# A change to a kernel

A Trainium2 kernel in raw Bass. Each change is traced through the code before it is run; then its result is given, and at the end why.

## The inputs

From the reference program:

~~~python
D_MODEL = 1024
BATCH = 1
SEQ = 256
DEPTH = 2
GRID_W = 64
CTX_LEN = 256
N_MIXERS = 3
N_MOD = 9
D_FF = 2816
MACARON_W = 0.5
NORM_EPS = 1e-6
NEG_INF = -1e9
DA_HEADS = 8
DA_HEAD_DIM = 64
DA_Q_BLOCK = 128
ROPE_BASE = 10000.0
ROPE_PAIRS = DA_HEAD_DIM // 4
NA_HEADS = 16
NA_HEAD_DIM = D_MODEL // NA_HEADS
NA_ROWS = 8
NA_COLS = 16
RW_HEAD = 64
RW_HEADS = D_MODEL // RW_HEAD
RW_DECAY_LORA = 64
RW_AAA_LORA = 64
RW_GATE_LORA = 160
RW_LN_EPS = 64e-5
RMS_EPS = 1e-6
Q_BLOCK = 128
MLA_HEADS = 4
MLA_NOPE = 64
MLA_ROPE = 32
MLA_V = 64
MLA_Q_LORA = 256
MLA_KV_LORA = 128
MLA_WIDTH = MLA_HEADS * MLA_V
ROPE_THETA = 10000.0
GDN_HEADS = 4
GDN_DK = 128
GDN_DV = 128
GDN_CONV = 4
GDN_CHUNK = 64
GDN_WIDTH = GDN_HEADS * GDN_DV
MOBA_HEADS = 4
MOBA_DH = 64
MOBA_BLOCK = 256
MOBA_TOPK = 3
MOBA_WIDTH = MOBA_HEADS * MOBA_DH
T5_BUCKETS = 32
T5_MAX_DIST = 2048
MIX_WIDTH = MLA_WIDTH + GDN_WIDTH + MOBA_WIDTH
IN_COLS = sum(IN_SIZES)
_drawn_inputs = setup_inputs
def setup_inputs(seed=0):
    out = dict(first_inputs(seed))
    for name, value in second_inputs(seed + 1).items():
        if name != "x":
            out[name + "_2"] = value
    return out
def setup_inputs(seed=0):
    import zlib
    import numpy as np
    out = dict(_drawn_inputs(seed))
    spreads = {}
    factors = {'da_subln_g': 3.15,
     'na_rpb': 5.884,
     'norm_w_2': 6.126,
     'mla_q_norm_2': 8.0,
     'mla_kv_norm_2': 8.0,
     'gdn_norm_w_2': 8.0,
     't5_table_2': 3.663,
     'final_norm_w_2': 2.808}
    for name, (base, spread) in spreads.items():
        noise = np.random.default_rng([zlib.crc32(name.encode()), seed]).standard_normal(out[name].shape)
        drawn = base * np.exp(spread * noise) if base else spread * noise
        out[name] = __import__('jax').numpy.asarray(drawn.astype(out[name].dtype))
    for name, factor in factors.items():
        out[name] = (out[name] * factor).astype(out[name].dtype)
    return out
~~~

## The kernel

This version passes the check below. Parts that the changes do not touch are left out, as marked.

~~~python
from contextlib import ExitStack, contextmanager
import numpy as np
import concourse.bass as bass
from concourse import mybir
F32 = mybir.dt.float32
F32R = mybir.dt.float32r
ALU = mybir.AluOpType
ACT = mybir.ActivationFunctionType
AX = mybir.AxisListType
P = 128
D = 1024
DC = D // P
CTX, SEQ = 256, 256
T = CTX + SEQ
# ... lines 15 to 17 left out
F = 2816
# ... lines 19 to 39 left out
LEVELS = 7
CONV = 4
TAB = 384
# ... lines 43 to 69 left out
    tok = np.arange(SEQ)
# ... lines 71 to 121 left out
        self.first, self.count, self.turn = first, count, None
    def take(self):
        bank = self.first + self.n % self.count
        free = self.n // self.count
        if self.turn is not None:
            free = self.turn + free
        return bank, self.up(), free
# ... lines 129 to 131 left out
        before = [t.n for t, _ in tallies]
# ... lines 133 to 144 left out
def build(nc, A, out, const, tab_dram, rows_dram):
    with ExitStack() as ctx:
        def sb(name, shape):
            return ctx.enter_context(nc.sbuf_tensor(name, shape, F32))
        def sem(name):
            return ctx.enter_context(nc.semaphore(name))
        banks = ctx.enter_context(nc.psum_tensor("banks", [P, 8, 512], F32))
        psum = [banks[:, b, :] for b in range(8)]
# ... lines 153 to 175 left out
        with nc.sbuf_tensor("ada_buf", [P, 768 + DC * ADA_N], F32) as ada_buf:
# ... lines 177 to 190 left out
        tline = probn[0:5, 0, 0:TAB]
# ... lines 192 to 251 left out
        Xm, XT, Ym, LmT = [uv[:, j, :, a:a + P] for j in range(2) for a in (0, P)]
# ... lines 253 to 284 left out
        ada_full = sem("ada_full")
        fill_in = [sem(f"fill_in{j}") for j in range(2)]
        ada_rows = sem("ada_rows")
# ... lines 288 to 318 left out
        line_ready = sem("line_ready")
# ... lines 320 to 343 left out
        hb_free = [sem(f"hb_free{b}") for b in range(8)]
        hw_full = sem("hw_full")
        hg_full = sem("hg_full")
# ... lines 347 to 367 left out
        low_ready = sem("low_ready")
        ym_ready = sem("ym_ready")
# ... lines 370 to 375 stand in the diff
        lat_ready = sem("lat_ready")
# ... lines 377 to 434 left out
        HY_PE_BANKS = steps("""
# ... lines 436 to 454 stand in the diff
            Re.0 C.5 Re.1 C.7 Re.2 C.6 Re.3 St.1 Re.4 Di.1.1 C.4 Re.5 C.3 Di.1.0 Re.6 Sc.1.0 Sc.1.1 St.0 Ga Re.7
            Di.0.0 Gb Di.0.1 Sc.0.0 Cu Cb.1 Cb.0 Ms Re.8 Md.1 Md.0 KK.0 Me.1 Sc.0.1 TL.0 Xa.0 Re.9 Lm.1.0 Xt.0 QK.0
            Lm.2.0 KK.1 QK.1 Me.0 Mp TL.1 Xa.1 P.1.0 C.8 Lm.1.1 Lm.3.0 Xt.1 P.2.0 Lm.2.1 Re.10 P.1.1 Lm.4.0 Re.11
            Lm.3.1 Dv Mr.1 P.3.0 P.2.1 Mr.0 Lm.5.0 Re.12 Lm.4.1 P.4.0 As.0 As.1 Dq At.0 P.3.1 At.1 As.2 As.3 Lm.5.1
            Lm.6.0 At.2 P.5.0 At.3 Y.0 P.4.1 Y.2 Y.1 P.6.0 Lm.6.1 Y.3 P.5.1 Re.13 Re.14 P.6.1 As.4 F.4 At.4 As.5
            As.6 At.5 Y.4 At.6 Fz As.7 Fs Y.5 At.7 Fd.0 Fd.1 Y.6 V.0 Fc.0 Fc.1 V.2 Y.7 V.4 V.6 Rc Oe.0 Re.16 Oe.1
            Re.17 Ss.1 Oe.2 Re.18 Ss.2 Oe.3""")]
# ... lines 462 to 467 stand in the diff
            plan, uses, full = {}, [0] * 8, dict.fromkeys("wg", 0)
            def take(key, kind, taken, counted=1):
                full[kind] += counted
                plan[key] = (taken, [uses[b] for b in taken], full[kind])
                for b in taken:
                    uses[b] += 1
# ... lines 474 to 493 left out
        HP, HB_USES = hy_products()
        FIN_BANKS = ((0, 1), (7, 2))
        HY_DIAGS = [tok for tok in HY_DVE if tok[0] in ("Di", "Md", "Fd")]
        HY_STATS = [tok for tok in HY_DVE if tok[0] in ("St", "Ms", "Fs")]
        def hy_diag(tok):
            a = {"Di": lambda g, p: (8 * g + 4 * p, 4), "Md": lambda p: (16 + 2 * p, 2), "Fd": lambda p: (24 + 4 * p, 4)}[tok[0]](*tok[1:])
            return (*a, diags[HY_DIAGS.index(tok) % 2])
        HALF_W = STAT_W // 2
        TAIL = (FC - F0) * P
        STAGES = ["ffn00", "da", "ffn01", "ffn10", "na", "ffn11", "hy0", "hy1"]
# ... lines 504 to 510 stand in the diff
        DA_LEAD, DA_REST = 30, 32
# ... lines 512 to 517 left out
        def da_rot(n):
            g, i = da_unit(n)
            first = 4 if g == 0 else 2
# ... lines 521 to 526 left out
            def take(key, bank=None, counted=1):
                nonlocal full, turn
                full += counted
                if bank is None:
                    bank = turn % 2
                    turn += 1
                plan[key] = (bank, uses[bank], full)
                uses[bank] += 1
# ... lines 535 to 551 left out
        GA, GA_USES = da_products()
# ... lines 553 to 571 left out
        NG, NG_USES = na_products()
# ... lines 573 to 584 left out
        for st in run:
# ... lines 586 to 595 left out
        def _(sp):
# ... lines 597 to 611 left out
            def stream(n, parts):
# ... lines 613 to 617 left out
                if nblk.n == 0:
# ... lines 619 to 625 left out
                    first = 1
                else:
                    first = 0
# ... lines 629 to 730 left out
        def _(pe):
            gemm, small, opsum = Banks(0, 4), Banks(4, 2), Banks(6, 2)
# ... lines 733 to 748 left out
            def ada_turn(o=psum[7]):
                n = tl["adat"].now()
                tl["adat"].up()
                pe.wait_ge(ada_rows, n + 1)
                if not isinstance(n, int) or n:
                    pe.wait_ge(ada_added, n)
                nc.tensor.transpose(o[:, 0:P], adarow, ident).then_inc(ada_turned, 1)
            def ada_columns(o=psum[6]):
                n = tl["ada"].now()
                tl["ada"].up()
                pe.wait_ge(ada_summed, tl["summed"].up())
                pe.wait_ge(ada_rows, n)
                for st_ in range(2):
                    for j in range(4):
                        ins = mm(o[32 * j:32 * j + 32, 0:P], pick[:, st_, :], ada_sum[:, st_, j * P:j * P + P],
                                 start=(st_ == 0), stop=(st_ == 1))
                ins.then_inc(ada_full, 1)
# ... lines 766 to 858 left out
            def postnorm(st, c0):
# ... lines 860 to 887 left out
                o, turned = (psum[0], psum[1]) if to in ("da", "na") else (psum[6], psum[7])
# ... lines 889 to 923 left out
                return [x[(slice(None), *at)] for x in pair]
# ... lines 925 to 941 stand in the diff
            def da_heads():
# ... lines 943 to 946 left out
                def ga(*key):
                    slot, before, _ = GA[key]
# ... lines 949 to 956 left out
                pe.wait_ge(ada_rows, tl["ada"].n)
                pe.wait_ge(ada_added, tl["ada"].n - 1)
# ... lines 959 to 1043 left out
            def na_heads():
# ... lines 1045 to 1048 left out
                def unit_bank(m):
                    slot, before, _ = NG["unit", m]
# ... lines 1051 to 1061 left out
                for m in NA_STEPS:
                    g, i = da_unit(m)
                    n, j = divmod(m, 2)
                    if m == NA_TURN:
                        slot, before, _ = NG["turn", m]
# ... lines 1067 to 1130 left out
            def hybrid(l):
# ... lines 1132 to 1139 left out
                def take(*key):
                    taken, uses, _ = HP[(l, *key)]
                    for b, n in zip(taken, uses):
                        if n:
                            pe.wait_ge(hb_free[b], n)
                    return psum[taken[0]]
                def four(o, pairs):
                    for h in range(GH):
                        parts = pairs(h)
                        for k, (a, b) in enumerate(parts):
                            ins = mm(o[:, h * P:h * P + P], a, b, start=(k == 0), stop=(k == len(parts) - 1))
                    ins.then_inc(hg_full, 1)
                def turned(o, src):
                    for h in range(GH):
                        ins = nc.tensor.transpose(o[:, h * P:h * P + P], src(h), ident)
                    ins.then_inc(hg_full, 1)
                for tok in HY_PE:
# ... lines 1157 to 1205 left out
                    elif kind == "Gt":
                        pe.wait_ge(we_done, count(l, HY_ACT, "We", 11))
# ... lines 1208 to 1212 left out
                    elif kind == "St":
                        g = at_[0]
                        pe.wait_ge(silu_set, last(l, HY_ACT, ("S", 3 + 2 * g), ("S", 4 + 2 * g)))
# ... lines 1216 to 1221 left out
                    elif kind in ("Di", "Fd"):
                        _, _, d = hy_diag(tok)
                        pe.wait_ge(hd_ready, l * len(HY_DIAGS) + HY_DIAGS.index(tok) + 1)
                        o = take(*tok)
                        mm(o, ones, d, start=True, stop=True).then_inc(hg_full, 1)
                    elif kind == "T":
                        src, t = at_
                        if src == 4:
                            pe.wait_ge(qk_ready, last(l, HY_DVE, ("Sc", 1, 0), ("Sc", 1, 1)))
                        else:
                            pe.wait_ge(silu_set, last(l, HY_ACT, ("S", 7), ("S", 8)))
# ... lines 1233 to 1241 left out
                    elif kind == "KK":
                        t = at_[0]
                        pe.wait_ge(qk_ready, last(l, HY_DVE, ("Sc", 1, 0), ("Sc", 1, 1)))
                        four(take(*tok), lambda h: [(cvo[:, 4 + h, t * P:t * P + P], cvo[:, 4 + h, t * P:t * P + P])])
                    elif kind == "QK":
                        t = at_[0]
                        pe.wait_ge(qk_ready, last(l, HY_DVE, ("Sc", 0, 0), ("Sc", 0, 1), ("Sc", 1, 0), ("Sc", 1, 1)))
                        four(take(*tok), lambda h: [(cvo[:, 4 + h, t * P:t * P + P], cvo[:, h, t * P:t * P + P])])
                    elif kind == "TL":
                        t = at_[0]
                        pe.wait_ge(low_ready, count(l, HY_DVE, "KK", t))
                        turned(take(*tok), lambda h: LT[:, 4 * t + h, :])
                    elif kind == "TY":
                        t = at_[0]
                        pe.wait_ge(ym_ready, count(l, HY_DVE, "TL", t))
                        turned(take(*tok), lambda h: Ym[:, 4 * t + h, :])
                    elif kind == "L":
                        m, t = at_
# ... lines 1260 to 1266 stand in the diff
                        m, t = at_
                        pe.wait_ge(y_ready, count(l, HY_ACT, "L", m, t))
# ... lines 1269 to 1284 stand in the diff
                            pe.wait_ge(f_ready, count(l, HY_ACT, "F", 1))
                            four(take(*tok), lambda h: [(ktok[:, h, :], Um[:, h, :])])
                        elif i == 3:
                            pe.wait_ge(f_ready, count(l, HY_ACT, "F", 1))
                            pe.wait_ge(at_ready, count(l, HY_DVE, "QK", 0))
                            four(take(*tok), lambda h: [(Um[:, h, :], ATm[:, h, :])])
                        elif i == 4:
# ... lines 1292 to 1298 stand in the diff
                            pe.wait_ge(f_ready, count(l, HY_ACT, "F", 5))
                            pe.wait_ge(q_ready, l + 1)
                            pe.wait_ge(at_ready, count(l, HY_DVE, "QK", 1))
                            four(take(*tok), lambda h: [(S1[:, h, :], qg[:, h, :]), (Um[:, 4 + h, :], ATm[:, 4 + h, :])])
                    elif kind == "Fs":
                        pe.wait_ge(f_ready, count(l, HY_ACT, "F", 6))
# ... lines 1305 to 1310 left out
                    elif kind == "Ms":
                        pe.wait_ge(we_done, last(l, HY_ACT, ("We", 0), ("We", 1)))
# ... lines 1313 to 1320 left out
                    elif kind == "Md":
                        _, _, d = hy_diag(tok)
                        pe.wait_ge(hd_ready, l * len(HY_DIAGS) + HY_DIAGS.index(tok) + 1)
                        o = take(*tok)
                        mm(o[:, 0:SEQ], ones, d[:, 0:SEQ], start=True, stop=True).then_inc(hg_full, 1)
                    elif kind == "Mq":
                        p = at_[0]
                        pe.wait_ge(mla_in, 32 * (l + 1))
                        pe.wait_ge(lat_ready, count(l, HY_DVE, "Me", 0))
# ... lines 1330 to 1336 left out
                    elif kind == "Mk":
                        p = at_[0]
                        pe.wait_ge(mla_in, 32 * (l + 1))
                        pe.wait_ge(lat_ready, count(l, HY_DVE, "Me", 1))
# ... lines 1341 to 1346 left out
                    elif kind == "Mv":
                        t = at_[0]
                        pe.wait_ge(mla_in, 32 * (l + 1))
                        pe.wait_ge(lat_ready, count(l, HY_DVE, "Me", 1))
                        o = take(*tok)
                        mm(o, ckv[:, t * P:t * P + P], wukv[:, :], start=True, stop=True).then_inc(hg_full, 1)
                    elif kind == "Mr":
                        p = at_[0]
                        pe.wait_ge(mq_ready, count(l, HY_ACT, "Mq", p))
# ... lines 1356 to 1358 left out
                    elif kind == "Mp":
                        pe.wait_ge(we_done, count(l, HY_ACT, "We", 1))
                        pe.wait_ge(mk_ready, count(l, HY_ACT, "Mk", 0))
# ... lines 1362 to 1393 left out
                    elif kind == "Av":
                        i = at_[0]
                        it, t = items[i], items[i]["tile"]
                        if i < 4:
                            pe.wait_ge(mv_ready, last(l, HY_ACT, *[("Mv", kt) for kt in range(t + 1)]))
                        else:
                            pe.wait_ge(we_done, count(l, HY_ACT, "We", 14))
                        pe.wait_ge(hprobT_ready, count(l, HY_ACT, "At", i))
# ... lines 1402 to 1407 left out
                    elif kind == "O":
                        b, j = at_
                        cols = slice(j * P, j * P + P)
                        if b == 0:
# ... lines 1412 to 1414 left out
                            pe.wait_ge(u_ready, u0 + DC + count(0, HY_DVE, "V", 2 * j))
# ... lines 1416 to 1441 left out
            for k in range(DC):
# ... lines 1443 to 1448 left out
                b, _, _ = gemm.take()
# ... lines 1450 to 1459 left out
            ada_turn()
            head_mul(1)
            ada_turn()
            for st in run:
                c0, streams = shape_of(st)
                if st.startswith("ffn"):
                    u0 = tl["u"].n
# ... lines 1467 to 1473 stand in the diff
                                if st == run[0]:
# ... lines 1475 to 1483 left out
                                w, all_in = by_halves()
# ... lines 1485 to 1497 stand in the diff
                        if part == 0:
                            gates(True, carries)
                        if c0:
                            gates(False, carries, True)
                        with repeat(pe, kc // 2 - (part == 0) - (c0 > 0), (gemm, 4), (tl["w"], 2), *ada) as i:
                            gates(False, carries)
                        if st == run[0] and part == 1:
# ... lines 1505 to 1508 left out
                            mm(o[0:5, 0:TAB], t5w[:, :], c("hot")[0:33, :], start=True, stop=True).then_inc(small_full, 1)
# ... lines 1510 to 1527 left out
            def final_turn(b):
                pe.wait_ge(fin_in, b + 1)
                for t in range(2):
                    bank_ = FIN_BANKS[b // 2][t]
                    if b % 2 == 0:
                        pe.wait_ge(hb_free[bank_], HB_USES[bank_])
# ... lines 1534 to 1545 left out
        def _(act):
            gemm, small = Banks(0, 4), Banks(4, 2)
# ... lines 1548 to 1550 left out
            def do(ins, *signals):
                ins.then_inc(act_step, 1)
                act.wait_ge(act_step, own.up())
                for s in signals:
                    act.sem_inc(s, 1)
            A_ = nc.scalar.activation
            def product(pool=None):
                pool = pool or gemm
                b, full, _ = pool.take()
                act.wait_ge(gemm_full if pool is gemm else small_full, full)
                return psum[b], (gemm_free if pool is gemm else small_free)[b - pool.first]
            def ada_load(n, i, h):
                l, c = divmod(n, N_MOD * D // ADA_N)
                ks = slice(ADA_KS[h][0], ADA_KS[h][-1] + 1)
                cols = slice(c * ADA_N, (c + 1) * ADA_N) if i is None else bass.ds(i * ADA_N + c * ADA_N, ADA_N)
                act.dma_start(adaw[ADA_HEAD - 1][:, ks, :], ada_cols[l][:, ks, cols]).then_inc(ada_half[h], 16)
            def fill_load(st, js):
                for j in js:
                    l, c = divmod(tl["ada"].n + j, N_MOD * D // ADA_N)
                    for dst, k0, k1 in fill_parts(st, j):
                        act.dma_start(dst, ada_cols[l][:, k0:k1, c * ADA_N:(c + 1) * ADA_N]).then_inc(fill_in[j], 16)
            def fill_bank(to):
                return psum[0] if to in ("da", "na") else psum[6]
            def ada_out(o=psum[6], *free):
                n = tl["ada"].now()
                tl["ada"].up()
                act.wait_ge(ada_full, n + 1)
                if not isinstance(n, int) or n:
                    act.wait_ge(ada_turned, n)
                do(A_(adarow, o[:, 0:P], ACT.Copy), ada_rows, *free)
# ... lines 1581 to 1640 left out
            def da_heads():
# ... lines 1642 to 1645 left out
                for n in DA_STEPS:
# ... lines 1647 to 1656 left out
                    if i is not None:
                        slot, _, full = GA["unit", n]
# ... lines 1659 to 1691 left out
            def na_heads():
                negm0, probn0, pv0 = tl["negm"].n, tl["probn"].n, tl["pv"].n
                for m in NA_STEPS:
# ... lines 1695 to 1704 left out
                    if i is not None:
                        slot, _, full = NG["unit", m]
# ... lines 1707 to 1736 left out
            def hybrid(l):
# ... lines 1738 to 1742 left out
                def product(full_sem, *key):
                    taken, _, full = HP[(l, *key)]
                    act.wait_ge(full_sem, full)
                    return psum[taken[0]], hb_free[taken[0]]
                def by_head(o):
                    return o.rearrange("p (a n) -> p a n", n=P)
                for tok in HY_ACT:
# ... lines 1750 to 1758 left out
                    elif kind == "We":
# ... lines 1760 to 1774 left out
                        elif n == 1:
                            do(A_(ckv, o[:, 0:SEQ], ACT.Copy), free)
                            act.wait_ge(hg_full, HP[l, "St", 0][2])
# ... lines 1778 to 1786 left out
                    elif kind == "S":
                        n = at_[0]
                        act.wait_ge(conv_done, count(l, HY_DVE, "C", n))
# ... lines 1790 to 1805 left out
                    elif kind == "T":
                        src, t = at_
                        if src == 4:
                            act.wait_ge(conv_done, last(l, HY_DVE, ("C", 3), ("C", 4)))
                        o, free = product(hg_full, *tok)
                        do(A_(ktok if src == 4 else vtk[:, 4 * t:4 * t + 4, :], by_head(o), ACT.Copy), free, kv_turned)
                    elif kind == "De":
                        t = at_[0]
                        act.wait_ge(decay_in, count(l, HY_DVE, "Cb", t))
# ... lines 1815 to 1822 left out
                    elif kind == "TY":
                        t = at_[0]
                        o, free = product(hg_full, *tok)
                        do(A_(LT[:, 4 * t:4 * t + 4, :], by_head(o), ACT.Copy), free, lowT_ready)
                    elif kind == "L":
# ... lines 1828 to 1833 stand in the diff
                        o, free = product(hg_full, *tok)
                        if i < 6:
                            do(A_(dst, by_head(o), ACT.Copy), free, f_ready)
                        else:
                            do(A_(dst, by_head(o), ACT.Copy), free)
                            do(A_(hsq[:, 0:4, :], oraw, ACT.Square), f_ready)
                    elif kind == "Mq":
# ... lines 1841 to 1854 left out
                    elif kind == "As":
                        i = at_[0]
                        b, nk = i % 2, items[i]["nk"]
                        act.wait_ge(peak_ready, count(l, HY_DVE, "As", i))
                        if i >= 2:
                            act.wait_ge(hg_full, HP[l, "At", i - 2][2])
# ... lines 1861 to 1864 left out
                    elif kind == "At":
                        i = at_[0]
                        nt = items[i]["tile"] + 1
                        if i >= 2:
                            act.wait_ge(hg_full, HP[l, "Av", i - 2][2])
# ... lines 1870 to 1882 left out
                    elif kind == "U":
                        k = at_[0]
                        act.wait_ge(hw_full, HP[l, "W", HY_BLOCKS[-1]][2])
                        if k == 0:
                            act.wait_ge(y_taken, last(l, HY_DVE, *[("Y", i) for i in range(4)]))
                        elif k == 6:
                            act.wait_ge(y_taken, last(l, HY_DVE, *[("Y", i) for i in range(4, 8)]))
                        else:
                            act.wait_ge(y_scaled, count(l, HY_DVE, "Fc", k // 2 - 1))
                        A_(uR[:, 0, k:k + 2, CTX:T], yc[:, k:k + 2, :], ACT.Copy).then_inc(uh_ready, 1)
# ... lines 1893 to 1925 left out
            def head_shift():
                shift(0, 0, [0, 1], range(4))
                lead_next()
                for n in range(2):
                    ada_out()
                shift(0, 0, [0, 1], range(4, DC))
            for st in run:
                c0, streams = shape_of(st)
                if st in SUB:
                    l, sub = SUB[st]
                    if st == run[0]:
# ... lines 1937 to 1949 stand in the diff
                    for part, kc in enumerate((F0, FC - F0)):
                        carries = st in ADA_STAGES
                        ada, n0 = [(tl["ada"], 1)] if carries else [], tl["ada"].n
                        alone = [c0 > 0 and part == 0, c0 > 0]
                        def gate_pair(i, first, last):
                            for s in range(2):
                                o, _ = product()
# ... lines 1957 to 1970 left out
                        with repeat(act, kc // 2 - sum(alone), (gemm, 4), (own, 6 + len(ada)), (tl["g"], 2), (tl["gm"], 2),
                                    (tl["w0"], 32), (tl["w1"], 32), (tl["split"], 2), *ada) as i:
                            for s in range(2):
                                o, _ = product()
# ... lines 1975 to 1977 left out
                                gemm.up()
                                lead(s)
# ... lines 1980 to 1989 stand in the diff
                            fill_load(st, [0])
                        if part == 0:
                            for b in range(DC):
                                o, free = product()
                                do(A_(yT[:, b:b + 1, c0:T], o[:, 0:w].rearrange(one, a=1), ACT.Copy), free)
# ... lines 1995 to 1998 left out
                    for k in range(DC):
# ... lines 2000 to 2006 stand in the diff
                        if k < DC - 1:
# ... lines 2008 to 2049 left out
        def _(pool):
# ... lines 2051 to 2078 left out
        def _(dve):
            gemm, small = Banks(0, 4), Banks(4, 2)
# ... lines 2081 to 2084 left out
            def do(ins, *signals):
                ins.then_inc(vec_step, 1)
                dve.wait_ge(vec_step, own.up())
                for s in signals:
                    dve.sem_inc(s, 1)
            def product(pool=None):
                pool = pool or gemm
                b, full, _ = pool.take()
                dve.wait_ge(gemm_full if pool is gemm else small_full, full)
                return psum[b], (gemm_free if pool is gemm else small_free)[b - pool.first]
            def ada_add(o=psum[7], *free):
                n = tl["ada"].now()
                tl["ada"].up()
                dve.wait_ge(ada_turned, n + 1)
                if isinstance(n, int) and n < ADA_HEAD:
                    n = HEAD_PIECE[n]
                m = mods[:, 4 * n:4 * n + 4, :] if isinstance(n, int) else mods[:, bass.ds(n * 4, 4), :]
                do(V.tensor_tensor(m, m, o[:, 0:P].rearrange("p (a n) -> p a n", n=32)[:, :, 0:2], ALU.add),
                   ada_added, *free)
            made = [0, 0]
            def ada_partial(h):
                if h == 0:
                    dve.wait_ge(ada_full, tl["ada"].now() + 1)
                dve.wait_ge(ada_half[h], tl["landed0" if h == 0 else "landed1"].up(16))
                for k in ADA_KS[h]:
                    for s in range(2):
                        total, w, by = ada_sum[:, s, :], adak[ADA_HEAD - 1][k], sc[:, k, s:s + 1]
                        if k == 0:
                            ins = V.tensor_scalar(total, w, by, None, ALU.mult)
                        else:
                            dve.wait_ge(vec_step, made[s])
                            ins = stt(total, w, by, total, ALU.mult, ALU.add)
                        ins.then_inc(vec_step, 1)
                        made[s] = own.up()
                if h:
                    dve.wait_ge(vec_step, made[1])
                    dve.sem_inc(ada_summed, 1)
# ... lines 2122 to 2228 left out
            def residual(st, c0, streams, chunk, to):
# ... lines 2230 to 2277 left out
                first, x, root = stat[:, 0, 24:24 + nt], stat[:, 0, 20:20 + nt], stat[:, 1, 0:nt]
# ... lines 2279 to 2346 left out
            def da_heads():
                items = list(da_items())
                exp0, pv0 = tl["exp"].n, tl["pv"].n
                for n in DA_STEPS:
# ... lines 2351 to 2368 left out
                    if h is not None:
                        slot, _, full = GA["spread", h]
# ... lines 2371 to 2380 left out
                    if i is not None:
                        if i >= 4:
                            slot, _, full = GA["unit", n]
# ... lines 2384 to 2386 left out
                        if j is not None:
                            slot, _, full = GA["rot", n]
# ... lines 2389 to 2396 left out
                    if h is not None:
                        slot, _, full = GA["stats", h]
# ... lines 2399 to 2412 left out
            def na_heads():
# ... lines 2414 to 2436 left out
                for m in NA_STEPS:
# ... lines 2438 to 2461 left out
                    if i is not None:
                        if i >= 4:
                            slot, _, full = NG["unit", m]
# ... lines 2465 to 2481 left out
            def hybrid(l):
# ... lines 2483 to 2493 left out
                def product(full_sem, *key):
                    taken, _, full = HP[(l, *key)]
                    dve.wait_ge(full_sem, full)
                    return psum[taken[0]], hb_free[taken[0]]
                def by_head(o):
                    return o.rearrange("p (a n) -> p a n", n=P)
# ... lines 2500 to 2511 left out
                for tok in HY_DVE:
# ... lines 2513 to 2570 left out
                    elif kind == "KK":
                        t = at_[0]
                        dve.wait_ge(decay_set, count(l, HY_ACT, "De", t))
# ... lines 2574 to 2577 left out
                    elif kind == "QK":
                        t = at_[0]
                        dve.wait_ge(decay_set, count(l, HY_ACT, "De", t))
# ... lines 2581 to 2601 left out
                    elif kind == "Xt":
                        a = slice(4 * at_[0], 4 * at_[0] + 4)
                        dve.wait_ge(lowT_ready, count(l, HY_ACT, "TY", at_[0]))
                        do(V.tensor_tensor(XT[:, a, :], LT[:, a, :], level(0), ALU.mult))
                        do(stt(XT[:, a, :], XT[:, a, :], -1.0, rep(ident, GH), ALU.mult, ALU.add), xt0_ready)
                    elif kind == "Lm":
                        m, t = at_
                        a = slice(4 * t, 4 * t + 4)
                        if m == 1:
                            dve.wait_ge(lowT_ready, count(l, HY_ACT, "TY", t))
                        else:
                            dve.wait_ge(hg_full, HP[l, "L", m - 1, t][2])
                        do(V.tensor_tensor(LmT[:, a, :], LT[:, a, :], level(m), ALU.mult), lm_ready)
# ... lines 2615 to 2628 stand in the diff
                        do(V.tensor_tensor(x, by_head(o), wide(gs[:, 13, 4:8], P), ALU.mult), free)
                        do(V.tensor_tensor(x, x, vtk[:, 4:8, :], ALU.add), r_ready)
# ... lines 2631 to 2633 left out
                    elif kind == "Fz":
                        dve.wait_ge(f_ready, count(l, HY_ACT, "F", 6))
                        dve.wait_ge(we_done, count(l, HY_ACT, "We", 9))
                        x = oraw[:, 0:2, :]
                        do(stt(x, x, vec[:, 1, V_GN + l:V_GN + l + 1], gz[:, 0:2, :]))
                    elif kind == "Fc":
# ... lines 2640 to 2644 left out
                        else:
                            do(stt(x, x, vec[:, 1, V_GN + l:V_GN + l + 1], two(o)), free)
                            dve.wait_ge(we_done, count(l, HY_ACT, "We", 10))
# ... lines 2648 to 2673 left out
                    elif kind == "As":
                        i = at_[0]
                        b, nk = i % 2, items[i]["nk"]
                        o, _ = product(hg_full, *tok)
                        do(V.reduce_max(negm[:, b, 1, :], two(o)[:, :, 0:nk], AX.X, negate=True), peak_ready)
                    elif kind == "At":
                        i = at_[0]
                        b, nk = i % 2, items[i]["nk"]
                        dve.wait_ge(hexp_ready, count(l, HY_ACT, "As", i))
# ... lines 2683 to 2686 left out
                    elif kind == "Y":
# ... lines 2688 to 2690 left out
                        dve.wait_ge(we_done, count(l, HY_ACT, "We", 2 if k < 2 else 15))
# ... lines 2692 to 2743 left out
            for k in range(DC):
                o, _ = product()
# ... lines 2746 to 2765 left out
            for st in run:
# ... lines 2767 to 2770 left out
                if st.startswith("ffn"):
# ... lines 2772 to 2774 left out
                    for part, kc in enumerate((F0, FC - F0)):
                        carries = st in ADA_STAGES
                        ada = [(tl["ada"], 1), (tl["landed0"], 16), (tl["landed1"], 16)] if carries else []
                        alone = [c0 > 0 and part == 0, c0 > 0]
                        def gate_pair(i, first, last):
                            for s in range(2):
                                _, free_a = product()
# ... lines 2782 to 2791 left out
                                do(V.tensor_tensor(gR[:, 1, k:k + 1, c0:T], half[:, s:s + 1, 0:w],
                                                   gR[:, 0, k:k + 1, c0:T].bitcast(F32), ALU.subtract), g_ready)
                            if last:
                                rest_next()
                        if alone[0]:
                            gate_pair(0, True, False)
# ... lines 2798 to 2807 stand in the diff
                                do(V.tensor_tensor(half[:, s, 0:w], half[:, s, 0:w], o[:, 0:w], ALU.mult),
                                   free_a, free_b, gm_ready)
                                rest(s)
                                dve.wait_ge(gh_ready, tl["gh"].up())
# ... lines 2812 to 2817 stand in the diff
                            for b in range(DC):
                                gemm.up()
                                if c0 and b == DC - 2:
                                    rest_halves()
# ... lines 2822 to 2830 stand in the diff
                    elif st == "ffn01":
                        for sb_ in range(2):
# ... lines 2833 to 2837 left out
                        coef_out(1, 2)
                    if st in ADA_STAGES:
# ... lines 2840 to 2845 stand in the diff
                        do(V.tensor_tensor(yT[:, k, c0:T], yT[:, k, c0:T], o[:, 0:w], ALU.add), free, y_added)
                    residual(st, c0, streams, add, to)
                elif st in ("da", "na"):
                    if st == "da":
                        dve.wait_ge(line_out, 16)
                        dve.wait_ge(lam_exp, 2)
                        do(V.tensor_tensor(lams[:, 4:5], lams[:, 3:4], lams[:, 2:3], ALU.subtract))
# ... lines 2853 to 2894 left out
~~~

## The check

Each version is built for the chip and then run in the instruction-level simulator with its race detector on. The run must end, and the outputs must be finite and agree with the reference within bounds. A version can fail by a data race, a semaphore race, a deadlock, NaN or inf, wrong values, a read of memory that it has not written, or a refusal by the build. The simulator fills memory that was never written with NaN and refuses most reads of bytes that still belong to an earlier tile.

## Change 1, to the kernel above

~~~diff
--- before.py
+++ after.py
@@ -370,6 +370,7 @@
         lowT_ready = sem("lowT_ready")
         x_ready = sem("x_ready")
         xt_ready = sem("xt_ready")
+        xt_turned = sem("xt_turned")
         y_ready = sem("y_ready")
         f_ready = sem("f_ready")
         r_ready = sem("r_ready")
@@ -436,19 +437,20 @@
             W.5.1 W.7.1 W.6.0 W.6.1 W.14.0 W.14.1 W.4.0 W.4.1 St.1@2 W.3.0 W.3.1 W.0.0 W.0.1 W.11.0
             Di.1.0@3 Di.1.1@4 St.0@5 Gt@2 W.1.0 KK.0@6 Di.0.0@7 Cb.1@2 Cu@3 Cb.0@4 Ms@5 T.4.0@7 Di.0.1@3 W.9.0
             W.9.1 Md.1@7 Md.0@4 KK.1@5 TL.0@2 Mv.1@6 Mk.0@7 TY.0@3 Mv.0@2 Mk.1@6 Mp@7 QK.0@3 QK.1@2 L.1.0@6 W.8.0
-            W.8.1 TL.1@3 P.1.0@65 W.2.0 TY.1@2 Mq.0@4 L.2.0@7 W.2.1 P.2.0@32 L.1.1@5 T.8.0@6 T.8.1@4 Mr.0@7 P.1.1@52
-            L.3.0@3 Mq.1@6 L.2.1@4 W.15.0 Mr.1@3 P.3.0@25 P.2.1@64 W.15.1 L.4.0@3 W.13.0 L.3.1@2 P.4.0@54 As.0@6
-            As.1@7 As.2@3 P.3.1@24 L.5.0@5 At.0@6 As.3@7 L.4.1@5 At.1@2 P.5.0@46 P.4.1@35 At.2@7 Av.0@2 L.6.0@4
-            Av.1@6 Av.2@7 At.3@2 P.6.0@4 L.5.1@3 Av.3@5 W.13.1 P.5.1@76 W.12.0 L.6.1@2 F.1@4 W.12.1 F.2@3 F.3@5
+            W.8.1 TL.1@3 P.1.0@6 W.2.0 TY.1@2 Mq.0@4 L.2.0@7 TX.1.0@6 W.2.1 P.2.0@3 L.1.1@5 T.8.0@6 T.8.1@4 Mr.0@7 P.1.1@5
+            L.3.0@2 TX.2.0@3 Mq.1@6 L.2.1@4 TX.1.1@5 W.15.0 Mr.1@3 P.3.0@2 P.2.1@6 W.15.1 L.4.0@3 TX.3.0@2 W.13.0 L.3.1@5
+            TX.2.1@6 P.4.0@4 As.0@2 As.1@7 As.2@3 P.3.1@5 L.5.0@6 TX.4.0@4 At.0@2 As.3@7 L.4.1@6 TX.3.1@5 At.1@2 P.5.0@4
+            P.4.1@5 At.2@7 Av.0@2 L.6.0@3 TX.5.0@4 Av.1@6 Av.2@7 At.3@2 P.6.0@4 L.5.1@3 TX.4.1@5 Av.3@2 W.13.1 P.5.1@5 W.12.0
+            L.6.1@2 TX.5.1@5 F.1@4 W.12.1 F.2@3 F.3@5
             As.4@6 P.6.1@7 W.10.0 F.4@2 As.5@4 F.5@3 As.6@5 At.4@7 F.6@6 Av.4@2 As.7@3 At.5@4 At.6@7 Fs@5 Av.5@2
             W.10.1 Av.6@6 At.7@4 Fd.0@5 Fd.1@3 O.0.0 Av.7@2 O.0.1 O.0.2 O.0.3 O.1.0 O.1.1 O.2.0 O.2.1 O.3.0
             O.3.1""")
         HY_PE = [tok for tok, _ in HY_PE_BANKS]
         HY_ACT = [tok for tok, _ in steps("""
             Ld.0 We.5 Ld.1 We.7 S.5 Ld.2 We.6 S.7 We.14 Ld.3 S.6 Ld.4 We.4 Ld.5 We.3 S.4 Ld.6 We.0 S.3 We.11 Ld.7 Gt Ge
-            We.1 Ld.8 T.4.0 De.1 De.0 Eg We.9 Ld.9 Mv.1 Mk.0 TY.0 Mv.0 Mk.1 L.1.0 We.8 Ld.10 TY.1 Mq.0 L.2.0 S.8
-            We.2 Ld.11 L.1.1 T.8.0 T.8.1 L.3.0 Mq.1 L.2.1 We.15 Ld.12 L.4.0 L.3.1 As.0 As.1 L.5.0 At.0 As.2 L.4.1
-            As.3 At.1 At.2 L.6.0 At.3 L.5.1 We.13 Ld.13 L.6.1 F.1 We.12 Ld.14 F.2 F.3 As.4 F.5 As.5 At.4 As.6 F.6
+            We.1 Ld.8 T.4.0 De.1 De.0 Eg We.9 Ld.9 Mv.1 Mk.0 TY.0 Mv.0 Mk.1 L.1.0 We.8 Ld.10 TY.1 Mq.0 L.2.0 TX.1.0 S.8
+            We.2 Ld.11 L.1.1 T.8.0 T.8.1 L.3.0 TX.2.0 Mq.1 L.2.1 TX.1.1 We.15 Ld.12 L.4.0 TX.3.0 L.3.1 TX.2.1 As.0 As.1 L.5.0
+            TX.4.0 At.0 As.2 L.4.1 TX.3.1 As.3 At.1 At.2 L.6.0 TX.5.0 At.3 L.5.1 TX.4.1 We.13 Ld.13 L.6.1 TX.5.1 F.1 We.12 Ld.14 F.2 F.3 As.4 F.5 As.5 At.4 As.6 F.6
             At.5 As.7 At.6 U.0 We.10 U.2 At.7 U.4 U.6 Ld.15 Ld.16 Sq.0 Ld.17 Sq.1 Ld.18 Sq.2 Sq.3
             Ld.19""")]
         HY_DVE = [tok for tok, _ in steps("""
@@ -462,6 +464,9 @@
         def count(l, order, *tok):
             same = [x for x in order if x[0] == tok[0]]
             return l * len(same) + same.index(tok) + 1
+        def x_count(l, m, t):
+            levels = [x for x in HY_DVE if x[0] == "P" and x[1] < LEVELS - 1]
+            return l * len(levels) + levels.index(("P", m, t)) + 1
         def last(l, order, *toks):
             return max(count(l, order, *tok) for tok in toks)
         def hy_products():
@@ -504,7 +509,7 @@
         run = STAGES
         ADA_STAGES = ("ffn00", "ffn01")
         FILLS = {"ffn00": 2, "da": 1, "ffn01": 2, "ffn10": 2, "na": 1}
-        ADA_KS = (range(0, DC // 2), range(DC // 2, DC))
+        ADA_KS = (range(0, 5), range(5, DC))
         DA_PIECE, DA_TURNS, NA_TURN = 4, (4, 12), 4
         DA_STEPS = range(-8, 38)
         OUT_STEP = 30
@@ -925,17 +930,20 @@
             u2 = (uR[:, 0], uR[:, 1])
             g2 = (gR[:, 0], gR[:, 1])
             def out_proj(src, c0, kc, ready, r0, turned):
-                def blocks(first):
-                    for b in range(4):
+                def blocks(first, bs=range(4)):
+                    for b in bs:
                         w = weights(b % 2, kc, P)
                         product3(gbank()[:, 0:T - c0],
                                  [(both(w, k, slice(0, P)), both(src, k, slice(c0, T)),
                                    (ready, r0 + k + 1) if first and b == 0 else None)
                                   for k in range(kc)]).then_inc(gemm_full, 1)
                 if turned:
-                    blocks(True)
+                    blocks(True, range(2))
+                    ada_columns()
+                    blocks(True, range(2, 4))
+                    blocks(False, range(2))
                     ada_turn()
-                    blocks(False)
+                    blocks(False, range(2, 4))
                 else:
                     with repeat(pe, DC // 4, (gemm, 4), (tl["w"], 4)) as i:
                         blocks(True)
@@ -1260,7 +1268,7 @@
                         if m == 1:
                             pe.wait_ge(x0_ready, count(l, HY_DVE, "Xa", t))
                         else:
-                            pe.wait_ge(x_ready, count(l, HY_DVE, "P", m - 1, t))
+                            pe.wait_ge(x_ready, x_count(l, m - 1, t))
                         pe.wait_ge(lm_ready, count(l, HY_DVE, "Lm", m, t))
                         four(take(*tok), lambda h: [(LmT[:, 4 * t + h, :], Xm[:, 4 * t + h, :])])
                     elif kind == "P":
@@ -1269,16 +1277,19 @@
                         if m == 1:
                             pe.wait_ge(xt0_ready, count(l, HY_DVE, "Xt", t))
                         else:
-                            pe.wait_ge(xt_ready, count(l, HY_DVE, "P", m - 1, t))
-                        take(*tok)
-                        taken = HP[(l, *tok)][0]
+                            pe.wait_ge(xt_turned, count(l, HY_ACT, "TX", m - 1, t))
                         if m < LEVELS - 1:
-                            four(psum[taken[0]], lambda h: [(XT[:, 4 * t + h, :], Ym[:, 4 * t + h, :])])
-                        four(psum[taken[-1]], lambda h: [(Ym[:, 4 * t + h, :], XT[:, 4 * t + h, :])])
+                            four(take(*tok), lambda h: [(XT[:, 4 * t + h, :], Ym[:, 4 * t + h, :])])
+                        else:
+                            four(take(*tok), lambda h: [(Ym[:, 4 * t + h, :], XT[:, 4 * t + h, :])])
+                    elif kind == "TX":
+                        m, t = at_
+                        pe.wait_ge(x_ready, x_count(l, m, t))
+                        turned(take(*tok), lambda h: Xm[:, 4 * t + h, :])
                     elif kind == "F":
                         i = at_[0]
                         if i == 1:
-                            pe.wait_ge(xt_ready, count(l, HY_DVE, "P", LEVELS - 1, 0))
+                            pe.wait_ge(xt_ready, 2 * l + 1)
                             pe.wait_ge(scaled_set, l + 1)
                             four(take(*tok), lambda h: [(XT[:, h, :], vtk[:, h, :])])
                         elif i == 2:
@@ -1292,7 +1303,7 @@
                             pe.wait_ge(f_ready, count(l, HY_ACT, "F", 2))
                             four(take(*tok), lambda h: [(cvo[:, 4 + h, P:2 * P], S1[:, h, :])])
                         elif i == 5:
-                            pe.wait_ge(xt_ready, count(l, HY_DVE, "P", LEVELS - 1, 1))
+                            pe.wait_ge(xt_ready, 2 * l + 2)
                             pe.wait_ge(r_ready, l + 1)
                             four(take(*tok), lambda h: [(XT[:, 4 + h, :], Rm[:, 4 + h, :])])
                         else:
@@ -1467,7 +1478,7 @@
                     tl["u"].up(DC * len(streams))
                     def gates(first, carries, halves=False):
                         for s in range(2):
-                            if s and (carries or first and st != run[0]):
+                            if s and first and st != run[0] and not carries:
                                 ada_turn()
                             if first and s == 0:
                                 os = [gbank()[:, 0:T - c0] for a in range(3)]
@@ -1485,13 +1496,15 @@
                             else:
                                 w = weights(s, DC, 2 * P)
                             for a in range(1 if first else 0, 2):
+                                if s and a and carries and not first:
+                                    ada_columns()
                                 o = gbank()
                                 product3(o[:, 0:T - c0],
                                          [(both(w, k, slice(a * P, a * P + P)), both(u2, k, slice(c0, T)),
                                            all_in if a == 0 and k == DC // 2 else None)
                                           for k in range(DC)]).then_inc(gemm_full, 1)
                         if carries:
-                            ada_columns()
+                            ada_turn()
                     for part, kc in enumerate((F0, FC - F0)):
                         carries = st in ADA_STAGES
                         ada = [(tl["ada"], 1), (tl["adat"], 1), (tl["summed"], 1)] if carries else []
@@ -1828,6 +1841,10 @@
                         m, t = at_
                         o, free = product(hg_full, *tok)
                         do(A_(Ym[:, 4 * t:4 * t + 4, :], by_head(o), ACT.Copy), free, y_ready)
+                    elif kind == "TX":
+                        m, t = at_
+                        o, free = product(hg_full, *tok)
+                        do(A_(XT[:, 4 * t:4 * t + 4, :], by_head(o), ACT.Copy), free, xt_turned)
                     elif kind == "F":
                         i = at_[0]
                         dst = {1: Um[:, 0:4, :], 2: S1, 3: oraw[:, :, 0:P], 5: Um[:, 4:8, :], 6: oraw[:, :, P:2 * P]}[i]
@@ -1937,13 +1954,10 @@
                         head_shift()
                     else:
                         shift(l, sub, [0, 1] if st == "na" else streams)
-                    if st == run[0]:
-                        ada_out()
-                    elif FILLS.get(run[run.index(st) - 1]):
+                    if st not in ADA_STAGES and FILLS.get(run[run.index(st) - 1]):
                         ada_out(fill_bank(st))
                 if st in ADA_STAGES:
-                    for h in range(2):
-                        ada_load(tl["ada"].n, None, h)
+                    ada_load(tl["ada"].n + 1, None, 0)
                 if st.startswith("ffn"):
                     w = T - c0
                     one = "p (a n) -> p a n"
@@ -1980,10 +1994,11 @@
                                 act.wait_ge(gm_ready, tl["gm"].up())
                                 do(A_(gR[:, 0, bass.ds(i * 2 + s + 2 * alone[0], 1), c0:T], half[:, s:s + 1, 0:w], ACT.Copy),
                                    gh_ready)
-                                if carries:
-                                    ada_load(n0 + 1, i, s)
-                            if carries:
-                                ada_out()
+                                if carries and s == 0:
+                                    ada_load(n0 + 1, i, 1)
+                                    ada_out()
+                                elif carries:
+                                    ada_load(n0 + 2, i, 0)
                         if alone[1]:
                             gate_pair(kc // 2 - 1, False, True)
                         if part == 1 and FILLS.get(st) and not carries:
@@ -2000,7 +2015,11 @@
                         gemm.up()
                         if k < DC - 2:
                             lead_next()
-                        if k == 2 and FILLS.get(st) == 2:
+                        if k == 4 and st in ADA_STAGES:
+                            ada_out()
+                            ada_load(tl["ada"].n, None, 1)
+                            fill_load(st, [1])
+                        elif k == 2 and FILLS.get(st) == 2 and st not in ADA_STAGES:
                             fill_load(st, [1])
                         act.wait_ge(y_added, tl["yadd"].up())
                         do(A_(triple(st, k)[:, 0, c0:T], yT[:, k, c0:T], ACT.Square), sq_ready)
@@ -2615,14 +2634,9 @@
                     elif kind == "P":
                         m, t = at_
                         a = slice(4 * t, 4 * t + 4)
-                        taken, _, full = HP[(l, *tok)]
-                        if m < LEVELS - 1:
-                            dve.wait_ge(hg_full, full - 1)
-                            do(V.tensor_tensor(Xm[:, a, :], Xm[:, a, :], by_head(psum[taken[0]]), ALU.subtract),
-                               hb_free[taken[0]], x_ready)
-                        dve.wait_ge(hg_full, full)
-                        do(V.tensor_tensor(XT[:, a, :], XT[:, a, :], by_head(psum[taken[-1]]), ALU.subtract),
-                           hb_free[taken[-1]], xt_ready, *([x_ready] if m == LEVELS - 1 else []))
+                        o, free = product(hg_full, *tok)
+                        x, ready = (Xm, x_ready) if m < LEVELS - 1 else (XT, xt_ready)
+                        do(V.tensor_tensor(x[:, a, :], x[:, a, :], by_head(o), ALU.subtract), free, ready)
                     elif kind == "F":
                         o, free = product(hg_full, *tok)
                         x = Rm[:, 4:8, :]
@@ -2798,10 +2812,6 @@
                         with repeat(dve, kc // 2 - sum(alone), (gemm, 4), (own, 6 + carries * (1 + 2 * DC)), (tl["silu"], 2), (tl["gh"], 2),
                                     (tl["split"], 2), *ada) as i:
                             for s in range(2):
-                                if carries:
-                                    ada_partial(s)
-                                if s and carries:
-                                    ada_add()
                                 _, free_a = product()
                                 o, free_b = product()
                                 dve.wait_ge(silu_ready, tl["silu"].up())
@@ -2812,6 +2822,10 @@
                                 k = bass.ds(i * 2 + s + 2 * alone[0], 1)
                                 do(V.tensor_tensor(gR[:, 1, k, c0:T], half[:, s:s + 1, 0:w],
                                                    gR[:, 0, k, c0:T].bitcast(F32), ALU.subtract), g_ready)
+                                if carries:
+                                    ada_partial(s)
+                            if carries:
+                                ada_add()
                         if alone[1]:
                             gate_pair(kc // 2 - 1, False, True)
                         if part == 0:
@@ -2822,9 +2836,6 @@
                                 else:
                                     rest_next()
                     if st == "ffn00":
-                        o, free = product(small)
-                        dve.wait_ge(ada_full, tl["ada"].n + 1)
-                        do(V.tensor_copy(tline, o[0:5, 0:TAB]), free, line_ready)
                         coef_out(0, 0)
                         coef_in(0, 1)
                         coef_out(0, 1)
@@ -2840,6 +2851,10 @@
                         for h in range(2):
                             tl[f"landed{h}"].up(16)
                     def add(k):
+                        if k == 4 and st == run[0]:
+                            o, free = product(small)
+                            dve.wait_ge(ada_full, tl["ada"].n + 1)
+                            do(V.tensor_copy(tline, o[0:5, 0:TAB]), free, line_ready)
                         if k == DC - 2 and st in ADA_STAGES:
                             ada_add()
                         o, free = product()
~~~

### Trace

1. Hunks in order.
 - Semaphore `xt_turned` is added.
 - `HY_PE_BANKS` and `HY_ACT` gain ten `TX` tokens; `P` keeps one bank; banks 2..7 are redistributed.
 - `x_count` is new.
 - `ADA_KS` goes from 4/4 to 5/3.
 - `out_proj(turned)` runs blocks 0,1, `ada_columns`, blocks 2-5, `ada_turn`, blocks 6,7.
 - PE `L`, `P`, `TX` and `F` waits change.
 - PE `gates` puts columns at s=1,a=1 and the turn at the end.
 - ACT gets `TX`, loses the early `ada_out` in ADA stages, and has loads and outs moved.
 - DVE `P` writes one operand; `ada_partial` and `ada_add` move after `g_ready`; `tline` moves into `add(4)`.

2. Hybrid data flow. `P.m.t` for m<6 computes the product from `XT` and `Ym`, and DVE subtracts it from `Xm`. `TX` transposes `Xm`, and ACT writes `XT`. Could ACT overwrite `XT` while `P.m` reads it? `TX` waits `x_ready`, which DVE signals after `hg_full` of `P.m`, so the reads have ended. Could DVE's `P.m+1` overwrite `Xm` under `TX.m`? DVE waits the later product on the PE, and the Trainium skill's TensorE page says matmuls complete in program order. Closed.

3. Counts. `x_ready` gets ten increments per layer (m=1..5, t=0,1), and `x_count` indexes exactly that filtered `HY_DVE` order. `xt_ready` gets two per layer, `P.6.0` before `P.6.1`; `F.1` waits 2l+1 and `F.5` waits 2l+2. `xt_turned` uses ACT's own order. The m=6 update reads `XT` after PE waited `TX.5` and completed its product. These match.

4. Does any bank order cycle? First trip: P.1.0@6 follows L.1.0@6 (ACT frees); TX.1.0@6 follows P.1.0; T.8.0@6 follows TX.1.0, in the same order on ACT. P.2.0@3 follows TL.1@3, which DVE takes before `P.1.0`. Middle: L.3.0@2 follows TY.1; TX.2.0@3, then Mr.1@3, then L.4.0@3, and DVE does `Mr.1` before `P.3.0`. P.2.1@6 follows Mq.1. L.3.1@5 follows TX.1.1. As.0@2 follows TX.3.0; At.0@2 follows As.0; L.5.0@6 follows TX.2.1; L.4.1@6 follows L.5.0. At.1@2 needs At.0, which ACT does before `As.3`, the step that waits for At.1.

5. Last trips: Av.0@2 follows At.1; L.6.0@3 follows As.2; At.3@2 needs DVE `Y.0`, which stands after DVE `At.3` and needs Av.0. Av.3@2 follows At.3; L.6.1@2 needs `Y.3`, before DVE `P.5.1`. F.3@5 follows TX.5.1, and P.6.1@7 follows `Y.2`. No cycle appears. Lines 474-493, which turn banks into counts, are left out; the old table already gave `P.6` one bank, so one-bank P entries are representable.

6. Ada counts. Let H be the head products, with H-1 rows, turns and adds done in the head. PE's first gates run no `ada_columns` and end with the turn of piece H-1. ACT's iteration 0 outputs it on `ada_full>=H`. DVE's iteration 0 makes sum 1 and adds after turn H. The 22 chunks of F give 11 pairs: 11 sums, 11 outs, 11 turns, 10 columns. `out_proj` adds column 11 and turn 12, ACT outputs at k=4, and DVE adds at k=6. Sums and columns are both 11; full is H+11, exactly what the last out asks.

7. Loads. Half 0: initial piece n+1=H, then `n0+2+i`; half 1: `n0+1+i`. In iteration 0 both halves hold piece H. The last half 0 is H+11, and after the k=4 out `ada_load(tl["ada"].n, None, 1)` is also H+11. Each half has 12 loads against 11 waits plus the later `landed` bump. `fill_load` for piece 1 still sees n=H+11. The split is consistent: 5*2+3*2=16 instructions equals `2*DC`, so `own` at 6+17 holds.

8. Is an `adaw` half overwritten while DVE reads it? At s=0, ACT has waited `gm_ready`, which follows the previous iteration's `ada_partial(1)`; it loads half 1. At s=1, `gm_ready` follows `ada_partial(0)`; it loads half 0. DVE's `do` waits `vec_step` up to its own count before `sem_inc`, so the earlier reads are complete. Closed.

9. The first `ada_load` loses the direct `ada_full` guard that the removed `ada_out` gave. For ffn00, `head_mul(1)` is the last printed PE head product and stands before the second `ada_turn`. Any shift that needs that turned piece orders the load behind the product. The bodies of `shift` and `head_mul` are left out. For ffn01, `fill_parts("da", 0)` and the place of its product are left out too, so whether the destination is this buffer cannot be read. The risk stays open, but no printed line shows a race.

10. `ada_sum`: DVE `ada_partial(0)` waits `ada_full>=now+1`. After iteration 0, `now` is H, so it waits for column H+1, which read sum 1. PE issues it in the next gates at s=1,a=1. DVE reaches that partial only after iteration 1's s=0 gate work. For PE to reach the column it needs the s=1,a=0 bank, freed by iteration 0's s=1 work, and that is done. The column also needs rows H, already out. The a=1 product comes after the column, and DVE's s=1 products wait behind `partial(0)`, which that column releases. No cycle.

11. `out_proj` at k=4: block 4 needs bank 0 from add 0. ACT's out needs column 11 (issued after block 1) and turn H+10. PE's turn 12 follows blocks 4,5 and needs rows H+11 from ACT at k=4, which follows `y_added` 3. DVE's k=6 add needs that turn but not block 6. It runs.

12. `tline` at `add(4)`: DVE's n is H+10, so it waits full H+11, column 11, before writing `probn`. The small product was issued in part 1. `coef_out` now runs ahead of that `small` take, and the `line_ready` consumer is left out. If the consumer waited ahead of the down weights it would hang, but nothing printed places it there. The da stage waits `line_out` later.

13. Forecast. The TX chain, banks and ada counts close on both ends. The riskiest new access is the early load into `adaw[ADA_HEAD - 1]`: in the loop it is closed by `act.wait_ge(gm_ready, ...)`, and at stage entry it rests on unseen lines. A race there, then a hang on `line_ready`, are the residual risks. The version is expected to pass.

Verdict before the run: it passes the check (chance of passing: 63 in 100).

### Result

The version failed with a data race.

~~~text
RaceCondition: Single-core race (core 0)
WRITE(ada_buf) without proper synchronization with prior op READ(ada_buf) which is PE instruction #3413, but this WRITE is only synchronized with PE instructions through #3412. The current op is SDMA packets on HWDGE queue of Activation (qActDynamicHW) engines 0,1,2,3,4,5,6,7,8,9,10,11,12,13,14,15 (#46 on engine 0).
Prior Instruction I-3890 :  PE Matmult wait:S[ada_rows]>=19 out=[dt.float32@banks_set+3072:[[4096, 32], [1, 128]]] in=[dt.float32@ada_buf_set+768:[[4864, 128], [1, 128]], dt.float32@silu_c_set:[[256, 128], [1, 32]]] start_tensor_calc=True stop_tensor_calc=False tile_size=(128, 32) tile_position=(0, 0) 
Current Instruction I-12790 : ACT DMACopy out=[dt.float32@ada_buf_set+768:[[4864, 128], [512, 5], [1, 512]]] in=[dt.float32@in_ada_w_set+9438208:[[9216, 128], [1179648, 5], [1, 512]]] queue=qActDynamicHW mode=Copy oob_is_err=True cce_op=AluOpType.bypass single_packet=False ant_dge_precooked=True  update:S[ada_half0]+=16
~~~

## Trying a fix

Step 9 left this open, for `ffn01`. Column 1024 of layer 1 makes the five-row load piece 20. Instruction #3413, waiting `ada_rows>=19`, belongs to piece 19's product into bank 6. The load needs that product's `ada_full` count, `tl["ada"].n + 1`, without moving `ada_out` back.

~~~diff
--- before.py
+++ after.py
@@ -1958,4 +1958,5 @@
                         ada_out(fill_bank(st))
                 if st in ADA_STAGES:
+                    act.wait_ge(ada_full, tl["ada"].n + 1)
                     ada_load(tl["ada"].n + 1, None, 0)
                 if st.startswith("ffn"):
~~~

The last matmul of piece 19 raises `ada_full` to 20, and the wait puts both half loads behind its reads. The removed `ada_out` waited for the same count at the same place, so a new deadlock is unlikely, and no tally moves. `ffn00` gets the same guard. The race stopped the run at `ffn01`, so the new hybrid banks and the later ada pieces may still hide a fault. Chance of passing: 74 in 100.

The patched version passed the check.

The pass confirms that the wait closes the race and that nothing behind it fails; the patched version was not run on a chip. It cures the fault and keeps `ada_out` in its new place; the wait also holds back what ACT issues after it. The line that raises `ada_full` to 20 is left out; that the race is gone with this wait alone shows that the count comes after the product's reads. The same wait at `ffn00` is not proven necessary by this run.

## Why change 1 failed

The rule that decides the case comes from the message: a DMA write into `ada_buf` must be ordered after the PE's reads of the same bytes. Before the change the entry `ada_out` supplied that order. Its `act.wait_ge(ada_full, n + 1)` stood ahead of the load on ACT's own queue.

The Trainium skill's overview calls unsynchronised access to the same memory by independent engines a real hazard, so weights could be overwritten before the product reads them. Whether the timing would hit on a chip is not run.

The trace in hindsight. Step 9 stood at the right place, but ended with "no printed line shows a race", and step 13 turned that into an expected pass. For ffn00 it leaned on an unprinted shift to order the load behind the product; for ffn01 it named no ordering at all and let the unprinted destination stand as the answer.

The printed code gave strong warning. The old load of `tl["ada"].n` came after the `tl["ada"].up()` inside `ada_out`. The new load of `n + 1` names the same piece without the wait, and no printed line replaces it at stage entry. The entry to ffn01 needed its own count, because its pending product is likely a fill and not a head product; step 6 counted ffn00 only. The destination of that fill is not printed, so this overlap could be suspected strongly but not proved.

Step 8 holds for the loop, where `gm_ready` comes after gate products that PE issues behind the pending product; it does not reach the entry load. The `line_ready` hang feared in step 13 did not occur in the patched version, which leaves those lines alone.

To carry over. When a change moves a consumer that also held the wait on a product, check that each DMA reload of that product's operand buffer is still ordered after the product's reads, by a wait on its completion semaphore or by another wait that implies it, and do so at every stage entry as well as in the loop.
